# A change to a kernel

A Trainium2 kernel in Tile for eight cores. Each change is traced through the code before it is run; then its result is given, and at the end why.

## The inputs

From the reference program:

~~~python
D_MODEL = 1024
BATCH = 1
SEQ = 512
DEPTH = 1
GRID_W = 64
CTX_LEN = 256
RET_W = D_MODEL // 2
RET_HEADS = 4
RET_HEAD_DIM = RET_W // RET_HEADS
RET_CHUNK = 128
ROPE_BASE = 10000.0
ROPE_FREQS = RET_HEAD_DIM // 4
FNET_W = D_MODEL // 4
FNET_GROUPS = 4
FNET_GROUP_DIM = FNET_W // FNET_GROUPS
GMLP_W = D_MODEL // 4
GMLP_GROUPS = 4
GMLP_GROUP_DIM = GMLP_W // GMLP_GROUPS
GMLP_CHUNK = 128
N_BRANCH = 3
D_FF = 4 * D_MODEL
EPS = 1e-6
IN_W = 4 * RET_W + FNET_W + 2 * GMLP_W + N_BRANCH * D_MODEL
IN_SPLITS = (RET_W, 2 * RET_W, 3 * RET_W, 4 * RET_W, 4 * RET_W + FNET_W,
             4 * RET_W + FNET_W + GMLP_W, 4 * RET_W + FNET_W + 2 * GMLP_W)
kernel_name = "hybrid_retention_fourier_sgu_prefix_dit"
_first_inputs = setup_float32
_narrow_inputs = setup_float32
~~~

The reference program's inputs, by name, type and shape, before any split over the cores:

~~~text
x: bfloat16 [1, 512, 1024]
c: bfloat16 [1, 1024]
ctx: bfloat16 [1, 256, 1024]
c_ctx: bfloat16 [1024]
w_mod: bfloat16 [1, 1024, 6144]
b_mod: bfloat16 [1, 6144]
g_pre_mix: bfloat16 [1, 1024]
g_post_mix: bfloat16 [1, 1024]
g_pre_mlp: bfloat16 [1, 1024]
g_post_mlp: bfloat16 [1, 1024]
w_in: bfloat16 [1, 1024, 5888]
ret_decay_logit: bfloat16 [1, 2, 4]
sgu_w_s: bfloat16 [1, 4, 128, 128]
sgu_b_s: bfloat16 [1, 4, 128]
sgu_norm: bfloat16 [1, 256]
w_branch_a: bfloat16 [1, 512, 1024]
w_branch_b: bfloat16 [1, 256, 1024]
w_branch_c: bfloat16 [1, 256, 1024]
w_out: bfloat16 [1, 1024, 1024]
w_up: bfloat16 [1, 1024, 4096]
w_down: bfloat16 [1, 4096, 1024]
~~~

## The kernel

This version passes the check below.

~~~python
import numpy as np
import ml_dtypes
from concourse import mybir
import concourse.bass as bass
from concourse.masks import make_identity
BF = mybir.dt.bfloat16
F32 = mybir.dt.float32
ACT = mybir.ActivationFunctionType
ALU = mybir.AluOpType
AX = mybir.AxisListType
C8 = ("core_a", "core_b", "hbm")
GROUPS = [list(range(8))]
EPS = 1e-6
def input_shard_spec():
    ab = ("core_a", "core_b")
    return {
        "c": (None, C8),
        "c_ctx": (C8,),
        "w_mod": (None, C8, None),
        "ret_decay_logit": (None, None, ab),
        "sgu_w_s": (None, ab, None, None),
        "sgu_b_s": (None, ab, None),
        "sgu_norm": (None, ab),
        "w_branch_a": (None, None, C8),
        "w_branch_b": (None, None, C8),
        "w_branch_c": (None, None, C8),
        "w_out": (None, C8, None),
        "w_up": (None, None, C8),
        "w_down": (None, C8, None),
    }
def _tables():
    freqs = 10000.0 ** (-np.arange(32) / 32.0)
    shared = np.zeros((128, 400))
    fa = np.outer(freqs, np.arange(8))
    fb = np.outer(freqs, np.arange(64))
    for q in range(2):
        shared[64 * q:64 * q + 32, 0:8] = np.cos(fa)
        shared[64 * q:64 * q + 32, 8:16] = np.sin(fa)
        shared[64 * q + 32:64 * q + 64, 16:80] = np.cos(fb)
        shared[64 * q + 32:64 * q + 64, 80:144] = np.sin(fb)
    i = np.arange(64)
    shared[i + 64, 144 + i] = -1.0
    shared[i, 144 + i + 64] = 1.0
    jk = np.outer(i, i) * (2 * np.pi / 64)
    shared[0:64, 272:336] = np.cos(jk) / 8.0
    shared[0:64, 336:400] = -np.sin(jk) / 8.0
    per = np.zeros((2, 128, 778))
    p = np.arange(128)
    for half in range(2):
        for res in range(4):
            k = half * 256 + 4 * np.arange(64) + res
            th = (np.outer(p, k) % 512) * (2 * np.pi / 512)
            c, sn = np.cos(th) / np.sqrt(512.0), np.sin(th) / np.sqrt(512.0)
            per[half, :, res * 128:res * 128 + 128] = np.concatenate([c, sn], axis=1)
            if res == 1:
                per[half, :, 512:640] = np.concatenate([-sn, c], axis=1)
            if res == 3:
                per[half, :, 640:768] = np.concatenate([sn, -c], axis=1)
        per[half, :, 768:772] = shared[:, 4 * half:4 * half + 4]
        per[half, :, 772:776] = shared[:, 8 + 4 * half:12 + 4 * half]
        per[half, :, 776] = half * 256
    return shared.astype(ml_dtypes.bfloat16), per.astype(ml_dtypes.bfloat16)
def kernel(tc, ins, outs):
    nc = tc.nc
    V, S, P, T, Y = nc.vector, nc.scalar, nc.gpsimd, nc.tensor, nc.sync
    shared_np, per_np = _tables()
    shared_d = nc.inline_tensor(shared_np, name="shared_tab")
    per_d = nc.inline_tensor(per_np, name="percore_tab")
    from contextlib import ExitStack
    with ExitStack() as es:
        pool = es.enter_context(tc.sbuf_pool(name="sb", bufs=1))
        psp = es.enter_context(tc.psum_pool(name="ps", bufs=8))
        es.enter_context(tc.manual_schedule())
        def sb(shape, dt, name, tag=None):
            return pool.tile(shape, dt, name=name, tag=tag or name)
        cnt = [0]
        def bank(shape=(128, 512), dt=F32):
            cnt[0] += 1
            return psp.tile(list(shape), dt, name=f"bk{cnt[0]}", tag="bk")
        def after(later, earlier, reason="pace"):
            tc.add_manual_dep(later.ins, earlier.ins.name,
                              mybir.DependencyInfo(mybir.DependencyClass.Sync, mybir.DependencyReason.DATA), reason=reason)
        R1 = sb([128, 8, 32], F32, "R1")
        R2 = sb([128, 8, 32], F32, "R2")
        G = sb([128, 8, 512], BF, "G")
        RY = [[sb([128, 8, 128], BF, f"RY{a}{i}") for i in range(2)] for a in range(2)]
        H = [[sb([128, 8, 128], BF, f"H{a}{i}") for i in range(2)] for a in range(2)]
        RV = [[sb([128, 8, 128], BF, f"RV{a}{i}") for i in range(2)] for a in range(2)]
        OG = [sb([128, 8, 256], BF, f"OG{i}") for i in range(2)]
        cc = es.enter_context(tc.collective(
            replica_groups=GROUPS, sems=17,
            shared_outs=[R1[:], R2[:], G[:]] + [t[:] for z in (RY, H, RV) for w in z for t in w] + [o[:] for o in OG]))
        sems = list(cc.sems)
        def gather(dst, src):
            s = sems.pop(0)
            inc = cc.remote_dma_broadcast_einops(dst, src, remote_sem=s, repeat="R p f -> S p R f")
            cc.wait_inc(s, inc, acquire=[dst])
        def a2a(dst, src):
            s = sems.pop(0)
            inc = cc.remote_dma_broadcast_einops(dst, src, remote_sem=s, rearrange="R p S f -> S p R f")
            cc.wait_inc(s, inc, acquire=[dst])
        cT = sb([128, 2], BF, "cT")
        xs = sb([128, 4, 1024], BF, "xs", "xs_h")
        cs = sb([128, 2, 1024], BF, "cs", "cs_h")
        wm = sb([128, 6144], BF, "wm", "wm_dd")
        wk = sb([128, 8, 128], BF, "wk")
        wv = sb([128, 8, 128], BF, "wv")
        wq = sb([128, 8, 128], BF, "wq")
        wg = sb([128, 8, 128], BF, "wg")
        wfuv = sb([128, 8, 3, 64], BF, "wfuv")
        wgt = [sb([128, 8, 128], BF, f"wgt{i}") for i in range(3)]
        per = sb([128, 778], BF, "per")
        sh = sb([128, 400], BF, "sh")
        xo = sb([64, 1024], BF, "xo")
        wa = sb([128, 4, 128], BF, "wa")
        wbc = sb([128, 4, 128], BF, "wbc")
        wo = sb([128, 1024], BF, "wo")
        wup = sb([128, 8, 512], BF, "wup")
        wdn = sb([128, 4, 1024], BF, "wdn")
        xv = ins["x"][0].rearrange("(t p) d -> p t d", p=128)
        win = ins["w_in"][0].rearrange("(k p) n -> p k n", p=128)
        Y.dma_start(out=cT[:, 0:1], in_=ins["c"][0, :].rearrange("(p o) -> p o", o=1))
        S.dma_start(out=cT[:, 1:2], in_=ins["c_ctx"][:].rearrange("(p o) -> p o", o=1))
        wmd = S.dma_start(out=wm[:, 0:2048], in_=ins["w_mod"][0, :, 0:2048])
        S.preload_act_table_set("natural_log_exp_and_others")
        Y.dma_start(out=xs[:, 0, :], in_=xv[:, 0, :])
        for t in range(1, 4):
            Y.dma_start(out=xs[:, t, :], in_=xv[:, t, :])
        pid = Y.partition_id()
        hh = pid // 2
        half_ = pid % 2
        q_ = [wmd]
        def load(out, in_, win_=3, dep=None):
            d = Y.dma_start(out=out, in_=in_)
            if dep is not None:
                after(d, dep)
            elif len(q_) >= win_:
                after(d, q_[-win_])
            q_.append(d)
            return d
        base_b = sb([128, 1], BF, "base_b")
        Y.dma_start(out=base_b[:], in_=per_d[bass.ds(half_, 1), :, 776:777].rearrange("o p f -> p (o f)"))
        load(wk[:], win[:, :, bass.ds(hh * 128 + 512, 128)], dep=wmd)
        load(wv[:], win[:, :, bass.ds(hh * 128 + 1024, 128)])
        load(sh[:], shared_d[:])
        load(per[:], per_d[bass.ds(half_, 1)].rearrange("o p f -> p (o f)"))
        load(cs[:], ins["ctx"][0].rearrange("(t p) d -> p t d", p=128))
        load(wq[:], win[:, :, bass.ds(hh * 128, 128)])
        for b_ in range(3):
            load(wfuv[:, :, b_, :], win[:, :, bass.ds(hh * 64 + 2048 + 256 * b_, 64)])
        load(wg[:], win[:, :, bass.ds(hh * 128 + 1536, 128)])
        for i in range(3):
            load(wgt[i][:], win[:, :, bass.ds(pid * 128 + 2816 + 1024 * i, 128)])
        for a in range(2):
            load(xo[32 * a:32 * a + 32], ins["x"][0, bass.ds(pid * 32 + 256 * a, 32), :])
        load(wa[:], ins["w_branch_a"][0].rearrange("(k p) n -> p k n", p=128))
        load(wbc[0:64], ins["w_branch_b"][0].rearrange("(k p) n -> p k n", p=64))
        load(wbc[64:128], ins["w_branch_c"][0].rearrange("(k p) n -> p k n", p=64))
        load(wo[:], ins["w_out"][0])
        ident = sb([128, 128], BF, "ident")
        make_identity(nc, ident[:])
        vrow1 = sb([24, 128], BF, "vrow1")
        vrow2 = sb([56, 128], BF, "vrow2")
        bm = ins["b_mod"][0].rearrange("(j p) -> j p", p=128)
        P.dma_start(out=vrow1[0:16, :], in_=bm[0:16, :])
        P.dma_start(out=vrow1[16:24, :], in_=ins["g_pre_mix"][0].rearrange("(j p) -> j p", p=128))
        lgt = sb([128, 2], BF, "lgt")
        P.dma_start(out=lgt[:], in_=ins["ret_decay_logit"][0].rearrange("a b -> b a").broadcast_to([128, 2]))
        iot = sb([128, 640], F32, "iot", "iot_a")
        P.iota(iot[:], pattern=[[1, 640]], base=-384, channel_multiplier=-1, allow_small_or_imprecise_dtypes=True)
        wu = sb([128, 512], BF, "wu")
        V.memset(wu[:], 0.0)
        epst = sb([128, 1], F32, "epst")
        V.memset(epst[:], EPS)
        one_d = sb([128, 128], BF, "one_d")
        V.memset(one_d[:], 1.0 / 1024.0)
        one_h = sb([128, 128], BF, "one_h")
        V.memset(one_h[:], 1.0 / 128.0)
        ones = sb([128, 64], BF, "ones")
        V.memset(ones[:], 1.0)
        def rsq(out, in_, bias=None):
            if bias is None:
                S.activation(out=out, in_=in_, func=ACT.Ln)
            else:
                S.activation(out=out, in_=in_, func=ACT.Ln, bias=bias)
            S.activation(out=out, in_=out, func=ACT.Exp, scale=-0.5)
        WB = bank()
        def warm(n, w=512):
            for _ in range(n):
                T.matmul(WB[:, 0:w], lhsT=wu[:, 0:128], rhs=wu[:, 0:w], start=True, stop=True)
        vpid = V.partition_id()
        vhalf = vpid % 2
        ce = sb([128, 2], F32, "ce")
        cb = sb([128, 2], BF, "cb")
        s1 = sb([128, 32], F32, "s1")
        sA = sb([128, 6], F32, "sA")
        sB = sb([128, 6], F32, "sB")
        rr = sb([128, 6], F32, "rr")
        junk = sb([128, 512], BF, "junk")
        junk2 = sb([128, 512], BF, "junk2")
        xb = [None] * 4
        def src(t):
            return xs[:, t, :] if t < 4 else cs[:, t - 4, :]
        def squares(t):
            S.activation(out=junk[:], in_=src(t)[:, 0:512], func=ACT.Square, scale=1.0 / 32.0, accum_out=sA[:, t:t + 1])
            V.scalar_tensor_tensor(out=junk2[:], in0=src(t)[:, 512:1024], scalar=1.0 / 1024.0, in1=src(t)[:, 512:1024],
                                   op0=ALU.mult, op1=ALU.mult, accum_out=sB[:, t:t + 1])
        def rnorm(t):
            c = slice(t, t + 1)
            V.scalar_tensor_tensor(out=sA[:, c], in0=sA[:, c], scalar=EPS, in1=sB[:, c], op0=ALU.add, op1=ALU.add)
            S.activation(out=rr[:, c], in_=sA[:, c], func=ACT.Ln)
            S.activation(out=rr[:, c], in_=rr[:, c], func=ACT.Exp, scale=-0.5)
        def scale_t(t):
            for a in range(2):
                V.tensor_scalar(out=src(t)[:, a * 512:a * 512 + 512], in0=src(t)[:, a * 512:a * 512 + 512], scalar1=rr[:, t:t + 1],
                                scalar2=None, op0=ALU.mult)
        def trans(t):
            for k in range(8):
                T.transpose(xb[k // 2][:, k % 2, t * 128:t * 128 + 128], src(t)[:, k * 128:k * 128 + 128], ident[:])
        warm(8)
        S.activation(out=ce[:], in_=cT[:], func=ACT.Exp, scale=-1.0)
        V.tensor_scalar(out=ce[:], in0=ce[:], scalar1=1.0, scalar2=None, op0=ALU.add)
        V.reciprocal(out=ce[:], in_=ce[:])
        V.tensor_tensor(out=cb[:], in0=cT[:], in1=ce[:], op=ALU.mult)
        squares(0)
        pm = bank([128, 16, 2])
        for j in range(16):
            T.matmul(pm[:, j, :], lhsT=wm[:, j * 128:j * 128 + 128], rhs=cb[:], start=True, stop=True)
        rnorm(0)
        scale_t(0)
        S.copy(out=s1[:], in_=pm[:].rearrange("p a b -> p (a b)"))
        gather(R1[:], s1[:])
        for i in range(4):
            xb[i] = bank([128, 2, 512], BF)
        trans(0)
        squares(1)
        rnorm(1)
        lx = sb([128, 2], F32, "lx")
        la = sb([128, 2], F32, "la")
        lg = sb([128, 2], F32, "lg")
        squares(2)
        scale_t(1)
        squares(3)
        rnorm(2)
        rnorm(3)
        warm(2)
        trans(1)
        scale_t(2)
        V.tensor_scalar(out=lx[:], in0=lgt[:], scalar1=-1.0, scalar2=None, op0=ALU.mult)
        V.tensor_tensor(out=la[:], in0=lx[:], in1=lgt[:], op=ALU.min)
        scale_t(3)
        vp = bank([128, 80], BF)
        T.transpose(vp[:, 0:24], vrow1[:], ident[0:24, 0:24])
        vT = sb([128, 80], F32, "vT")
        S.copy(out=vT[:, 0:24], in_=vp[:, 0:24])
        S.activation(out=la[:], in_=la[:], func=ACT.Exp)
        S.activation(out=la[:], in_=la[:], func=ACT.Ln, bias=1.0)
        warm(1)
        trans(2)
        m1 = sb([128, 32], F32, "m1")
        V.tensor_reduce(out=m1[:], in_=R1[:].rearrange("p r f -> p f r"), axis=AX.X, op=ALU.add)
        m1v = m1[:].rearrange("p (a b) -> p a b", b=2)
        V.tensor_tensor(out=m1v, in0=m1v, in1=vT[:, 0:16].unsqueeze(2).broadcast_to([128, 16, 2]), op=ALU.add)
        V.scalar_tensor_tensor(out=m1v[:, 8:16, :], in0=m1v[:, 8:16, :], scalar=1.0,
                               in1=vT[:, 16:24].unsqueeze(2).broadcast_to([128, 8, 2]), op0=ALU.add, op1=ALU.mult)
        warm(1)
        trans(3)
        warm(2)
        hT = sb([128, 8, 512], BF, "hT")
        hcT = sb([128, 8, 256], BF, "hcT")
        hq = sb([128, 8, 256], BF, "hq")
        nlg = sb([128, 1], F32, "nlg")
        basef = sb([128, 1], F32, "basef")
        bf_ = sb([128, 1], F32, "bf_")
        bb_ = sb([128, 1], F32, "bb_")
        P.tensor_copy(out=basef[:], in_=base_b[:])
        P.tensor_scalar(out=lg[:], in0=lgt[:], scalar1=0.0, scalar2=None, op0=ALU.min)
        P.tensor_tensor(out=lg[:], in0=lg[:], in1=la[:], op=ALU.subtract)
        P.tensor_scalar(out=nlg[:], in0=lg[:, 1:2], scalar1=-1.0, scalar2=None, op0=ALU.mult)
        P.tensor_scalar(out=bf_[:], in0=basef[:], scalar1=256.0, scalar2=lg[:, 0:1], op0=ALU.add, op1=ALU.mult)
        P.tensor_scalar(out=bb_[:], in0=basef[:], scalar1=-512.0, scalar2=nlg[:], op0=ALU.add, op1=ALU.mult)
        def modul(dst, srcp, k, b, eng):
            if eng:
                V.tensor_scalar(out=dst, in0=srcp, scalar1=m1v[:, 8 + k, b:b + 1], scalar2=m1v[:, k, b:b + 1], op0=ALU.mult, op1=ALU.add)
            else:
                S.activation(out=dst, in_=srcp, func=ACT.Identity, scale=m1v[:, 8 + k, b:b + 1], bias=m1v[:, k, b:b + 1])
        KO = (0, 2, 1, 3, 6, 7, 4, 5)
        for k, e in ((2, 1), (0, 0), (3, 1), (1, 0), (6, 1), (4, 0), (7, 1), (5, 1)):
            modul(hT[:, k, :], xb[k // 2][:, k % 2, :], k, 0, e)
        KT = bank()
        VB = bank([128, 4, 128])
        for k in KO:
            T.matmul(KT[:], lhsT=wk[:, k, :], rhs=hT[:, k, :], start=(k == 0), stop=(k == 5))
        for k in range(8):
            for t in range(4):
                T.matmul(VB[:, t, :], lhsT=hT[:, k, t * 128:t * 128 + 128], rhs=wv[:, k, :],
                         start=(k == 0 and t == 0), stop=(k == 7), skip_group_check=True)
        cosT = sb([128, 8, 64], BF, "cosT")
        sinT = sb([128, 8, 64], BF, "sinT")
        def rope_tab(o, a, b0):
            P.tensor_tensor(out=o[:], in0=a.unsqueeze(2).broadcast_to([128, 8, 64]),
                            in1=sh[:, b0:b0 + 64].unsqueeze(1).broadcast_to([128, 8, 64]), op=ALU.add)
        rope_tab(cosT, sh[:, 0:8], 16)
        rope_tab(sinT, sh[:, 8:16], 80)
        ws = sb([128, 128], BF, "ws")
        P.dma_start(out=ws[:], in_=ins["sgu_w_s"][0, 0])
        gnr = sb([128, 64], BF, "gnr")
        P.dma_start(out=gnr[:], in_=ins["sgu_norm"][:].broadcast_to([128, 64]))
        bsc = sb([128, 1], BF, "bsc")
        P.dma_start(out=bsc[:], in_=ins["sgu_b_s"][0, 0].rearrange("(p o) -> p o", o=1))
        M = sb([128, 640], BF, "M")
        MC = sb([128, 384], BF, "MC")
        Dp = sb([128, 640], F32, "Dp", "z0")
        Dn = sb([128, 640], F32, "Dn", "z1")
        F1 = sb([128, 640], BF, "F1")
        F2 = sb([128, 640], BF, "F2")
        E1 = sb([128, 384], BF, "E1")
        E2 = sb([128, 384], BF, "E2")
        DK = 128.0 ** -0.5
        V.tensor_copy(out=hq[:], in_=hT[:, :, bass.ds(vhalf * 256, 256)])
        V.tensor_scalar(out=Dp[:], in0=iot[:], scalar1=basef[:], scalar2=0.0, op0=ALU.add, op1=ALU.max)
        V.tensor_scalar(out=Dn[:], in0=iot[:], scalar1=basef[:], scalar2=0.0, op0=ALU.add, op1=ALU.min)
        S.activation(out=E1[:], in_=iot[:, 256:640], func=ACT.Exp, scale=lg[:, 0:1], bias=bf_[:])
        S.activation(out=E2[:], in_=iot[:, 256:640], func=ACT.Exp, scale=nlg[:], bias=bb_[:])
        ks = sb([128, 512], BF, "ks")
        S.activation(out=ks[:], in_=KT[:], func=ACT.Copy, scale=DK)
        kr = sb([128, 512], BF, "kr")
        kt = sb([128, 512], BF, "kt")
        cosf = cosT[:].rearrange("p a b -> p (a b)")
        sinf = sinT[:].rearrange("p a b -> p (a b)")
        P.tensor_tensor(out=kr[:], in0=ks[:], in1=cosf, op=ALU.mult)
        rot = sh[:, 144:272]
        RK = bank()
        T.matmul(RK[:], lhsT=rot, rhs=ks[:], start=True, stop=True)
        squares(4)
        squares(5)
        S.activation(out=F1[:], in_=Dp[:], func=ACT.Exp, scale=lg[:, 0:1])
        V.scalar_tensor_tensor(out=sA[:, 4:6], in0=sA[:, 4:6], scalar=EPS, in1=sB[:, 4:6], op0=ALU.add, op1=ALU.add)
        rsq(rr[:, 4:6], sA[:, 4:6])
        S.activation(out=F2[:], in_=Dn[:], func=ACT.Exp, scale=nlg[:])
        scale_t(4)
        scale_t(5)
        V.tensor_tensor(out=kt[:], in0=RK[:], in1=sinf, op=ALU.mult)
        P.tensor_tensor(out=MC[:], in0=E1[:], in1=E2[:], op=ALU.add)
        P.tensor_tensor(out=kr[:], in0=kr[:], in1=kt[:], op=ALU.add)
        P.tensor_tensor(out=M[:], in0=F1[:], in1=F2[:], op=ALU.mult)
        bm2 = bm[16:48, :]
        P.dma_start(out=vrow2[0:32, :], in_=bm2)
        for j, nm in enumerate(["g_post_mix", "g_pre_mlp", "g_post_mlp"]):
            P.dma_start(out=vrow2[32 + 8 * j:40 + 8 * j, :], in_=ins[nm][0].rearrange("(j p) -> j p", p=128))
        QB = bank([128, 256])
        for k in range(8):
            T.matmul(QB[:], lhsT=wq[:, k, :], rhs=hq[:, k, :], start=(k == 0), stop=(k == 7))
        cbk = [bank([128, 4, 256], BF) for _ in range(2)]
        KC = (0, 4, 1, 5, 2, 6, 3, 7)
        for t in range(2):
            for k in KC:
                T.transpose(cbk[k // 4][:, k % 4, t * 128:t * 128 + 128], src(4 + t)[:, k * 128:k * 128 + 128], ident[:])
        qs = sb([128, 256], BF, "qs")
        S.copy(out=qs[:], in_=QB[:])
        vv = sb([128, 6, 128], BF, "vv")
        S.copy(out=vv[:, 0:4, :], in_=VB[:])
        for k in range(4):
            modul(hcT[:, k, :], cbk[0][:, k, :], k, 1, 0)
            modul(hcT[:, 4 + k, :], cbk[1][:, k, :], 4 + k, 1, 1)
        RQ = bank([128, 256])
        T.matmul(RQ[:], lhsT=rot, rhs=qs[:], start=True, stop=True)
        UB = bank([128, 256])
        for c in range(2):
            for k in range(8):
                T.matmul(UB[:, 128 * c:128 + 128 * c], lhsT=hq[:, k, c * 128:c * 128 + 128],
                         rhs=wfuv[:, k, 1:3, :].rearrange("p b n -> p (b n)"), start=(k == 0), stop=(k == 7))
        qr = sb([128, 256], BF, "qr")
        qt = sb([128, 256], BF, "qt")
        uvg = sb([128, 256], F32, "uvg")
        ux = sb([128, 256], F32, "ux")
        GC = 2.0 * 0.7978845608028654
        V.tensor_scalar(out=ux[:], in0=UB[:], scalar1=-8.0, scalar2=None, op0=ALU.max)
        V.scalar_tensor_tensor(out=uvg[:], in0=ux[:], scalar=GC * 0.044715, in1=ux[:], op0=ALU.mult, op1=ALU.mult)
        V.scalar_tensor_tensor(out=uvg[:], in0=uvg[:], scalar=GC, in1=ux[:], op0=ALU.add, op1=ALU.mult)
        S.activation(out=uvg[:], in_=uvg[:], func=ACT.Exp, scale=-1.0)
        S.activation(out=uvg[:], in_=uvg[:], func=ACT.Ln, bias=1.0)
        S.activation(out=uvg[:], in_=uvg[:], func=ACT.Exp, scale=-1.0)
        V.tensor_tensor(out=qr[:], in0=qs[:], in1=cosf[:, bass.ds(vhalf * 256, 256)], op=ALU.mult)
        V.tensor_tensor(out=qt[:], in0=RQ[:], in1=sinf[:, bass.ds(vhalf * 256, 256)], op=ALU.mult)
        V.tensor_tensor(out=qr[:], in0=qr[:], in1=qt[:], op=ALU.add)
        CB = bank([128, 4, 128])
        for k in KC:
            T.matmul(CB[:, 0:2, :].rearrange("p a b -> p (a b)"), lhsT=wk[:, k, :], rhs=hcT[:, k, :], start=(k == 0), stop=(k == 7),
                     skip_group_check=True)
            for t in range(2):
                T.matmul(CB[:, 2 + t, :], lhsT=hcT[:, k, t * 128:t * 128 + 128], rhs=wv[:, k, :],
                         start=False, stop=(k == 7), skip_group_check=True)
        kc = sb([128, 256], BF, "kc")
        S.activation(out=kc[:], in_=CB[:, 0:2, :].rearrange("p a b -> p (a b)"), func=ACT.Copy, scale=DK)
        S.copy(out=vv[:, 4:6, :], in_=CB[:, 2:4, :])
        pr = sb([128, 6, 256], BF, "pr")
        def scores(j2):
            b = bank([128, 2, 256])
            for jj in range(2):
                j = 2 * j2 + jj
                lhs = kr[:, j * 128:j * 128 + 128] if j < 4 else kc[:, (j - 4) * 128:(j - 4) * 128 + 128]
                T.matmul(b[:, jj, :], lhsT=lhs, rhs=qr[:], start=True, stop=True)
            return b
        def masked(j2, b):
            for jj in range(2):
                j = 2 * j2 + jj
                mk = M[:, 384 - 128 * j:640 - 128 * j] if j < 4 else MC[:, 128 - 128 * (j - 4):384 - 128 * (j - 4)]
                V.tensor_tensor(out=pr[:, j, :], in0=b[:, jj, :], in1=mk, op=ALU.mult)
        b0 = scores(0)
        b1 = scores(1)
        FB = bank([128, 4, 64])
        for t in range(4):
            for k in range(8):
                T.matmul(FB[:, t, :], lhsT=hT[:, k, t * 128:t * 128 + 128], rhs=wfuv[:, k, 0, :], start=(k == 0), stop=(k == 7))
        b2 = scores(2)
        V.tensor_tensor(out=uvg[:], in0=uvg[:], in1=ux[:], op=ALU.mult)
        uv = uvg[:].rearrange("p (c x n) -> p c x n", c=2, x=2)
        sv = sb([128, 2], F32, "sv")
        for c in range(2):
            V.scalar_tensor_tensor(out=junk2[:, 0:64], in0=uv[:, c, 1, :], scalar=1.0 / 64.0, in1=uv[:, c, 1, :],
                                   op0=ALU.mult, op1=ALU.mult, accum_out=sv[:, c:c + 1])
        masked(0, b0)
        rsq(sv[:], sv[:], epst[:])
        fs = sb([128, 4, 64], F32, "fs")
        fe = sb([128, 2, 64], F32, "fe")
        fd = sb([128, 2, 64], BF, "fd")
        f02 = sb([128, 2, 64], BF, "f02")
        S.copy(out=fs[:], in_=FB[:])
        vn = sb([128, 2, 64], BF, "vn")
        su = sb([128, 2, 64], BF, "su")
        for c in range(2):
            V.scalar_tensor_tensor(out=vn[:, c, :], in0=uv[:, c, 1, :], scalar=sv[:, c:c + 1], in1=gnr[:], op0=ALU.mult, op1=ALU.mult)
        P.tensor_tensor(out=fe[:], in0=fs[:, 0:2, :], in1=fs[:, 2:4, :], op=ALU.add)
        P.tensor_tensor(out=fd[:], in0=fs[:, 0:2, :], in1=fs[:, 2:4, :], op=ALU.subtract)
        P.tensor_tensor(out=f02[:, 0, :], in0=fe[:, 0, :], in1=fe[:, 1, :], op=ALU.add)
        P.tensor_tensor(out=f02[:, 1, :], in0=fe[:, 0, :], in1=fe[:, 1, :], op=ALU.subtract)
        masked(1, b1)
        masked(2, b2)
        wst = sb([128, 128], BF, "wst")
        bw = bank([128, 128], BF)
        T.transpose(bw[:], ws[:], ident[:])
        S.copy(out=wst[:], in_=bw[:])
        bscf = sb([128, 1], F32, "bscf")
        P.tensor_copy(out=bscf[:], in_=bsc[:])
        UG = bank([128, 256])
        for k in range(8):
            T.matmul(UG[:], lhsT=wg[:, k, :], rhs=hq[:, k, :], start=(k == 0), stop=(k == 7))
        SG = bank([128, 2, 64])
        for c in range(2):
            T.matmul(SG[:, c, :], lhsT=wst[:], rhs=vn[:, c, :], start=True, stop=True)
        OT = bank([128, 256])
        for j in range(6):
            T.matmul(OT[:], lhsT=vv[:, j, :], rhs=pr[:, j, :], start=(j == 0), stop=(j == 5))
        pk = sb([128, 512], BF, "pk")
        FP = bank([64, 4, 128])
        T.matmul(FP[:, 1, :], lhsT=fd[:, 0, :], rhs=per[:, 128:256], start=True, stop=False)
        T.matmul(FP[:, 1, :], lhsT=fd[:, 1, :], rhs=per[:, 512:640], start=False, stop=True)
        T.matmul(FP[:, 3, :], lhsT=fd[:, 0, :], rhs=per[:, 384:512], start=True, stop=False)
        T.matmul(FP[:, 3, :], lhsT=fd[:, 1, :], rhs=per[:, 640:768], start=False, stop=True)
        T.matmul(FP[:, 0, :], lhsT=f02[:, 0, :], rhs=per[:, 0:128], start=True, stop=True)
        T.matmul(FP[:, 2, :], lhsT=f02[:, 1, :], rhs=per[:, 256:384], start=True, stop=True)
        th = sb([128, 256], F32, "th")
        gx = sb([128, 256], F32, "gx")
        V.tensor_scalar(out=gx[:], in0=UG[:], scalar1=-40.0, scalar2=None, op0=ALU.max)
        S.activation(out=th[:], in_=gx[:], func=ACT.Exp, scale=-1.0)
        S.activation(out=th[:], in_=th[:], func=ACT.Ln, bias=1.0)
        osq = sb([128, 256], BF, "osq")
        S.activation(out=osq[:], in_=OT[:], func=ACT.Square)
        fp = sb([64, 4, 128], BF, "fp")
        S.copy(out=fp[:], in_=FP[:])
        MS = bank([128, 256])
        T.matmul(MS[:], lhsT=one_h[:], rhs=osq[:], start=True, stop=True)
        ST = bank([128, 256], BF)
        for c in range(2):
            V.scalar_tensor_tensor(out=su[:, c, :], in0=SG[:, c, :], scalar=bscf[:], in1=uv[:, c, 0, :], op0=ALU.add, op1=ALU.mult)
            T.transpose(ST[64:128, c * 128:c * 128 + 128], su[:, c, :], ident[:])
        FO = bank([64, 4, 64])
        T.matmul(FO[:], lhsT=sh[0:64, 272:336], rhs=fp[:, :, 0:64], start=True, stop=False)
        T.matmul(FO[:], lhsT=sh[0:64, 336:400], rhs=fp[:, :, 64:128], start=False, stop=True)
        def gate_mm(i):
            b = bank()
            for k in range(8):
                T.matmul(b[:], lhsT=wgt[i][:, k, :], rhs=hT[:, k, :], start=(k == 0), stop=(k == 7))
            return b
        gate0 = gate_mm(0)
        V.tensor_tensor(out=gx[:], in0=OT[:], in1=gx[:], op=ALU.mult)
        ro = sb([128, 256], F32, "ro")
        S.activation(out=ro[:], in_=MS[:], func=ACT.Ln, bias=epst[:])
        V.tensor_copy(out=pk[64:128, 256:512], in_=ST[64:128, :])
        V.scalar_tensor_tensor(out=th[:], in0=ro[:], scalar=0.5, in1=th[:], op0=ALU.mult, op1=ALU.add)
        S.activation(out=th[:], in_=th[:], func=ACT.Exp, scale=-1.0)
        S.copy(out=pk[0:64, 256:512].rearrange("p (j r) -> p r j", r=4), in_=FO[:])
        pkw = V.tensor_tensor(out=pk[:, 0:256], in0=gx[:], in1=th[:], op=ALU.mult)
        gather(G[:], pk[:])
        S.preload_act_table_set("gelu_apprx_tanh_and_others")
        load(wm[:, 2048:6144], ins["w_mod"][0, :, 2048:6144], dep=pkw)
        J = sb([128, 4, 32], F32, "J")
        for g in range(2):
            P.tensor_tensor(out=J[:, g, :], in0=ident[:, 64 * g:64 * g + 32], in1=ident[:, 64 * g + 32:64 * g + 64], op=ALU.add)
        P.tensor_tensor(out=J[:, 0, :], in0=J[:, 0, :], in1=J[:, 1, :], op=ALU.add)
        for g in range(1, 4):
            P.tensor_copy(out=J[:, g, :], in_=J[:, 0, :])
        gs = []
        for i in range(3):
            b = gate0 if i == 0 else gate_mm(i)
            g_ = sb([128, 512], BF, f"gs{i}")
            S.activation(out=g_[:], in_=b[:], func=ACT.Tanh, scale=0.5)
            V.tensor_scalar(out=g_[:], in0=g_[:], scalar1=0.5, scalar2=0.5, op0=ALU.mult, op1=ALU.add)
            gs.append(g_)
        b = bank([128, 8, 64], BF)
        for k in range(8):
            T.transpose(b[:, k, :], xo[:, k * 128:k * 128 + 128], ident[0:64, 0:64])
        xoT = sb([128, 8, 64], F32, "xoT")
        V.tensor_copy(out=xoT[:], in_=b[:])
        vp2 = bank([128, 56], BF)
        T.transpose(vp2[:], vrow2[:], ident[0:56, 0:56])
        S.copy(out=vT[:, 24:80], in_=vp2[:])
        ma = sb([128, 512], BF, "ma")
        mb = sb([128, 512], BF, "mb")
        mc = sb([128, 512], BF, "mc")
        bbs = sb([128, 512], BF, "bbs")
        bcs = sb([128, 512], BF, "bcs")
        mg = sb([128, 512], BF, "mg")
        ddy = [[sb([128, 8, 4, 32], BF, f"ddy{a}{pp}") for pp in range(2)] for a in range(2)]
        s2 = sb([128, 32], F32, "s2")
        br = []
        for a in range(2):
            BA, BB, BC = bank([128, 256]), bank([128, 256]), bank([128, 256])
            br.append(BA)
            cols = slice(a * 256, a * 256 + 256)
            for h in range(4):
                T.matmul(BB[:], lhsT=wbc[0:64, h, :], rhs=G[0:64, 2 * h + a, 256:512], start=(h == 0), stop=(h == 3))
                T.matmul(BC[:], lhsT=wbc[64:128, h, :], rhs=G[64:128, 2 * h + a, 256:512], start=(h == 0), stop=(h == 3))
            S.copy(out=bbs[:, cols], in_=BB[:])
            S.copy(out=bcs[:, cols], in_=BC[:])
            for h in range(4):
                T.matmul(BA[:], lhsT=wa[:, h, :], rhs=G[:, 2 * h + a, 0:256], start=(h == 0), stop=(h == 3))
            maw = V.tensor_tensor(out=ma[:, cols], in0=br[a][:], in1=gs[0][:, cols], op=ALU.mult)
            V.tensor_tensor(out=mb[:, cols], in0=bbs[:, cols], in1=gs[1][:, cols], op=ALU.mult)
            V.tensor_tensor(out=mc[:, cols], in0=bcs[:, cols], in1=gs[2][:, cols], op=ALU.mult)
            V.tensor_tensor(out=mb[:, cols], in0=mb[:, cols], in1=mc[:, cols], op=ALU.add)
            V.tensor_tensor(out=mg[:, cols], in0=ma[:, cols], in1=mb[:, cols], op=ALU.add)
        S.preload_act_table_set("natural_log_exp_and_others")
        def yproj(a):
            for pp in range(2):
                for q2 in range(2):
                    b = bank([128, 2, 8, 32])
                    for qq in range(2):
                        ct = 2 * (2 * q2 + qq) + pp
                        T.matmul(b[:, qq].rearrange("p s t -> p (s t)"), lhsT=wo[:, ct * 128:ct * 128 + 128], rhs=mg[:, a * 256:a * 256 + 256],
                                 start=True, stop=True)
                    dst = ddy[a][pp][:, :, 2 * q2:2 * q2 + 2, :].rearrange("p s q t -> p q s t")
                    if q2 == 0:
                        V.tensor_copy(out=dst, in_=b[:])
                    else:
                        yw = S.copy(out=dst, in_=b[:])
                a2a(RY[a][pp][:], ddy[a][pp][:].rearrange("p s q t -> p s (q t)"))
            return yw
        yproj(0)
        pm2 = bank([128, 32])
        for j in range(32):
            T.matmul(pm2[:, j:j + 1], lhsT=wm[:, 2048 + j * 128:2176 + j * 128], rhs=cb[:, 0:1], start=True, stop=True)
        S.copy(out=s2[:], in_=pm2[:])
        gather(R2[:], s2[:])
        s2w = yproj(1)
        load(wup[:], ins["w_up"][0].rearrange("(k p) n -> p k n", p=128), dep=s2w)
        m2 = sb([128, 32], F32, "m2")
        V.tensor_reduce(out=m2[:], in_=R2[:].rearrange("p r f -> p f r"), axis=AX.X, op=ALU.add)
        V.tensor_tensor(out=m2[:], in0=m2[:], in1=vT[:, 24:56], op=ALU.add)
        def nat(ap):
            return ap.rearrange("p (q b) -> p b q", b=2)
        def st(ap):
            return ap.rearrange("p (b q) -> p b q", b=2)
        gg1 = sb([128, 8], F32, "gg1")
        V.tensor_tensor(out=st(gg1[:]), in0=nat(m2[:, 0:8]), in1=nat(vT[:, 56:64]), op=ALU.mult)
        sc2 = sb([128, 8], F32, "sc2")
        V.scalar_tensor_tensor(out=st(sc2[:]), in0=nat(m2[:, 16:24]), scalar=1.0, in1=nat(vT[:, 64:72]), op0=ALU.add, op1=ALU.mult)
        sh2 = sb([128, 8], BF, "sh2")
        V.tensor_copy(out=sh2[:], in_=m2[:, 8:16])
        gg2 = sb([128, 8], F32, "gg2")
        V.tensor_tensor(out=gg2[:], in0=m2[:, 24:32], in1=vT[:, 72:80], op=ALU.mult)
        dg = sb([128, 8, 128], BF, "dg")
        for ct in range(8):
            P.tensor_scalar(out=dg[:, ct, :], in0=ident[:], scalar1=gg2[:, ct:ct + 1], scalar2=None, op0=ALU.mult)
        def bc_t(v, n):
            return v.unsqueeze(1).broadcast_to([128, n, 32])
        def bc_c(v):
            return v.unsqueeze(2).broadcast_to([128, v.shape[1], 32])
        def two(shape, dt, name):
            return [sb(shape, dt, f"{name}{a}") for a in range(2)]
        sq, sqx = two([128, 8, 32], BF, "sq"), two([128, 8, 32], BF, "sqx")
        yg, hx, x1b = two([128, 8, 32], BF, "yg"), two([128, 8, 32], BF, "hx"), two([128, 8, 32], BF, "x1b")
        x1 = two([128, 8, 32], F32, "x1")
        h2 = two([128, 8, 32], BF, "h2")
        re_, ry, rx = two([128, 32], F32, "re"), two([128, 32], BF, "ry"), two([128, 32], BF, "rx")
        MST = [None, None]
        def yfold(a):
            for pp in range(2):
                t4 = slice(4 * pp, 4 * pp + 4)
                YB = bank([128, 128])
                YBv = YB[:].rearrange("p (q t) -> p q t", q=4)
                for r in range(8):
                    T.matmul(YB[:], lhsT=ident[:], rhs=RY[a][pp][:, r, :], start=(r == 0), stop=(r == 7))
                S.activation(out=sq[a][:, t4, :], in_=YBv, func=ACT.Square)
                V.tensor_tensor(out=yg[a][:, t4, :], in0=YBv, in1=bc_c(gg1[:, t4]), op=ALU.mult)
        def ystat(a):
            MST[a] = bank([128, 2, 32])
            for sl in range(8):
                T.matmul(MST[a][:, 0, :], lhsT=one_d[:], rhs=sq[a][:, sl, :], start=(sl == 0), stop=(sl == 7))
            rsq_(MST[a][:, 0, :], ry[a], a)
        def rsq_(src_, dst, a):
            S.activation(out=re_[a][:], in_=src_, func=ACT.Ln, bias=epst[:])
            S.activation(out=dst[:], in_=re_[a][:], func=ACT.Exp, scale=-0.5)
        def resid(a):
            V.tensor_tensor(out=yg[a][:], in0=yg[a][:], in1=bc_t(ry[a][:], 8), op=ALU.mult)
            V.tensor_tensor(out=x1[a][:].rearrange("p (b q) t -> p b q t", b=2), in0=yg[a][:].rearrange("p (b q) t -> p b q t", b=2),
                            in1=xoT[:, :, 32 * a:32 * a + 32].rearrange("p (q b) t -> p b q t", b=2), op=ALU.add)
            S.activation(out=sqx[a][:], in_=x1[a][:], func=ACT.Square)
            P.tensor_copy(out=x1b[a][:], in_=x1[a][:])
            V.tensor_tensor(out=hx[a][:], in0=x1[a][:], in1=bc_c(sc2[:]), op=ALU.mult)
        def xstat(a):
            for sl in range(8):
                T.matmul(MST[a][:, 1, :], lhsT=one_d[:], rhs=sqx[a][:, sl, :], start=(sl == 0), stop=(sl == 7))
            rsq_(MST[a][:, 1, :], rx[a], a)
        def send(a):
            for pp in range(2):
                t4 = slice(4 * pp, 4 * pp + 4)
                w = V.tensor_tensor(out=h2[a][:, t4, :], in0=hx[a][:, t4, :], in1=bc_t(rx[a][:], 4), op=ALU.mult)
                gather(H[a][pp][:], h2[a][:, t4, :].rearrange("p q t -> p (q t)"))
            return w
        yfold(0)
        ystat(0)
        yfold(1)
        resid(0)
        ystat(1)
        xstat(0)
        resid(1)
        send(0)
        xstat(1)
        lasth = send(1)
        load(wdn[:], ins["w_down"][0].rearrange("(k p) n -> p k n", p=128), dep=lasth)
        ubp = bank([128, 4])
        for f in range(4):
            for k in range(8):
                T.matmul(ubp[:, f:f + 1], lhsT=wup[:, k, f * 128:f * 128 + 128], rhs=sh2[:, k:k + 1], start=(k == 0), stop=(k == 7))
        ub = sb([128, 4], F32, "ub")
        S.copy(out=ub[:], in_=ubp[:])
        GB = bank([128, 256])
        for pp in range(2):
            for q in range(4):
                T.matmul(GB[32 * q:32 * q + 32, pp * 128:pp * 128 + 128], lhsT=ones[:, 0:32], rhs=dg[:, 2 * q + pp, :], start=True, stop=True)
        grow = sb([128, 256], BF, "grow")
        S.copy(out=grow[:], in_=GB[:])
        ar = sb([128, 2, 4, 256], BF, "ar")
        aa = sb([128, 2, 4, 256], BF, "aa")
        def up(a):
            UPB = [bank([128, 2, 256]) for _ in range(2)]
            for pp in range(2):
                for q in range(4):
                    for f in range(4):
                        T.matmul(UPB[f // 2][:, f % 2, :], lhsT=wup[:, 2 * q + pp, f * 128:f * 128 + 128],
                                 rhs=H[a][pp][:, :, 32 * q:32 * q + 32], start=(pp == 0 and q == 0 and f % 2 == 0),
                                 stop=(pp == 1 and q == 3), skip_group_check=True)
            for f in range(4):
                S.activation(out=ar[:, a, f, :], in_=UPB[f // 2][:, f % 2, :], func=ACT.Relu, bias=ub[:, f:f + 1])
                V.tensor_tensor(out=aa[:, a, f, :], in0=ar[:, a, f, :], in1=ar[:, a, f, :], op=ALU.mult)
        dda = [[sb([128, 8, 4, 32], BF, f"dda{a}{pp}", f"ddy{a}{pp}") for pp in range(2)] for a in range(2)]
        ssz = sb([128, 2, 2], F32, "ssz")
        sz1 = sb([128, 2], F32, "sz1")
        gz_ = two([128, 256], F32, "gz")
        x1t = two([128, 256], BF, "x1t")
        rze = sb([128, 2], F32, "rze")
        rz = sb([128, 2], F32, "rz")
        oo = two([128, 256], BF, "oo")
        def down(a, pp, q2):
            b = bank([128, 2, 8, 32])
            for qq in range(2):
                ct = 2 * (2 * q2 + qq) + pp
                for f in range(4):
                    T.matmul(b[:, qq].rearrange("p s t -> p (s t)"), lhsT=wdn[:, f, ct * 128:ct * 128 + 128], rhs=aa[:, a, f, :],
                             start=(f == 0), stop=(f == 3))
            dst = dda[a][pp][:, :, 2 * q2:2 * q2 + 2, :].rearrange("p s q t -> p q s t")
            if q2 == 0:
                V.tensor_copy(out=dst, in_=b[:])
            else:
                S.copy(out=dst, in_=b[:])
                a2a(RV[a][pp][:], dda[a][pp][:].rearrange("p s q t -> p s (q t)"))
        def fold(a, pp):
            Y2 = bank([128, 128])
            for r in range(8):
                for q in range(4):
                    T.matmul(Y2[32 * q:32 * q + 32, :], lhsT=RV[a][pp][:, r, 32 * q:32 * q + 32], rhs=ident[:], start=(r == 0), stop=(r == 7))
            S.activation(out=junk[:, 0:128], in_=Y2[:], func=ACT.Square, scale=1.0 / 32.0, accum_out=ssz[:, a, pp:pp + 1])
            V.tensor_tensor(out=gz_[a][:, pp * 128:pp * 128 + 128], in0=Y2[:], in1=grow[:, pp * 128:pp * 128 + 128], op=ALU.mult)
        def residt(a):
            XT = bank([128, 256], BF)
            for pp in range(2):
                for q in range(4):
                    T.transpose(XT[32 * q:32 * q + 32, pp * 128:pp * 128 + 128], x1b[a][:, 4 * pp + q, :], ident[:])
            V.tensor_copy(out=x1t[a][:], in_=XT[:])
        def zstat(a):
            V.tensor_tensor(out=sz1[:, a:a + 1], in0=ssz[:, a, 0:1], in1=ssz[:, a, 1:2], op=ALU.add)
            ZB = bank([128, 1])
            T.matmul(ZB[:], lhsT=J[:].rearrange("p a b -> p (a b)"), rhs=sz1[:, a:a + 1], start=True, stop=True)
            S.activation(out=rze[:, a:a + 1], in_=ZB[:], func=ACT.Ln, bias=epst[:])
            S.activation(out=rz[:, a:a + 1], in_=rze[:, a:a + 1], func=ACT.Exp, scale=-0.5)
        def fin(a):
            V.scalar_tensor_tensor(out=oo[a][:], in0=gz_[a][:], scalar=rz[:, a:a + 1], in1=x1t[a][:], op0=ALU.mult, op1=ALU.add)
            gather(OG[a][:], oo[a][:])
            for q in range(4):
                (Y if a == 0 or q % 2 == 0 else S).dma_start(
                    out=outs[0][0, 256 * a:256 * a + 256, 256 * q:256 * q + 256].rearrange("(r t) n -> t r n", t=32),
                    in_=OG[a][32 * q:32 * q + 32])
        residt(0)
        residt(1)
        up(0)
        up(1)
        for pp in range(2):
            for q2 in range(2):
                down(0, pp, q2)
        down(1, 0, 0)
        down(1, 0, 1)
        fold(0, 0)
        down(1, 1, 0)
        fold(0, 1)
        down(1, 1, 1)
        zstat(0)
        fin(0)
        fold(1, 0)
        fold(1, 1)
        zstat(1)
        fin(1)
~~~

## The check

Each version is built for the chip and then run in the instruction-level simulator with its race detector on. The run must end, and the outputs must be finite and agree with the reference within bounds. A version can fail by a data race, a semaphore race, a deadlock, NaN or inf, wrong values, a read of memory that it has not written, or a refusal by the build. The simulator fills memory that was never written with NaN and refuses most reads of bytes that still belong to an earlier tile. Tile gives a tile its slot at its first write; tiles of one tag take their slots in the order in which the code first writes them, while other ready work may be reordered; a deadlock over slots is found when the kernel is built. The race detector takes semaphore waits and drains, with what follows from them, as order. Queue order serves between TensorE's matmuls and transposes, except in the row-tile case below; on another engine it does not order a compute instruction's write after an earlier compute instruction's read, whatever the distance. It also counts as data races, when nothing orders them, two engines on one PSUM bank and 32-partition quadrant, reads included; two matmuls from different row tiles of one tiling mode into one bank and quadrant; and two Pool instructions in which different Q7 cores both read or both write the same 16 partitions, the cores being counted from each operand's start partition. A wait on an engine's compute instruction covers its earlier compute instructions. Most reads of SBUF or PSUM bytes last written under another tensor's name are refused, padding included.

## Change 1, to the kernel above

~~~diff
--- before.py
+++ after.py
@@ -217,7 +217,7 @@
         def trans(t):
             for k in range(8):
                 T.transpose(xb[k // 2][:, k % 2, t * 128:t * 128 + 128], src(t)[:, k * 128:k * 128 + 128], ident[:])
-        warm(8)
+        warm(12)
         S.activation(out=ce[:], in_=cT[:], func=ACT.Exp, scale=-1.0)
         V.tensor_scalar(out=ce[:], in0=ce[:], scalar1=1.0, scalar2=None, op0=ALU.add)
         V.reciprocal(out=ce[:], in_=ce[:])
@@ -243,7 +243,7 @@
         squares(3)
         rnorm(2)
         rnorm(3)
-        warm(2)
+        warm(3)
         trans(1)
         scale_t(2)
         V.tensor_scalar(out=lx[:], in0=lgt[:], scalar1=-1.0, scalar2=None, op0=ALU.mult)
@@ -255,7 +255,7 @@
         S.copy(out=vT[:, 0:24], in_=vp[:, 0:24])
         S.activation(out=la[:], in_=la[:], func=ACT.Exp)
         S.activation(out=la[:], in_=la[:], func=ACT.Ln, bias=1.0)
-        warm(1)
+        warm(2)
         trans(2)
         m1 = sb([128, 32], F32, "m1")
         V.tensor_reduce(out=m1[:], in_=R1[:].rearrange("p r f -> p f r"), axis=AX.X, op=ALU.add)
@@ -318,10 +318,9 @@
         E2 = sb([128, 384], BF, "E2")
         DK = 128.0 ** -0.5
         V.tensor_copy(out=hq[:], in_=hT[:, :, bass.ds(vhalf * 256, 256)])
-        V.tensor_scalar(out=Dp[:], in0=iot[:], scalar1=basef[:], scalar2=0.0, op0=ALU.add, op1=ALU.max)
-        V.tensor_scalar(out=Dn[:], in0=iot[:], scalar1=basef[:], scalar2=0.0, op0=ALU.add, op1=ALU.min)
         S.activation(out=E1[:], in_=iot[:, 256:640], func=ACT.Exp, scale=lg[:, 0:1], bias=bf_[:])
-        S.activation(out=E2[:], in_=iot[:, 256:640], func=ACT.Exp, scale=nlg[:], bias=bb_[:])
+        squares(4)
+        squares(5)
         ks = sb([128, 512], BF, "ks")
         S.activation(out=ks[:], in_=KT[:], func=ACT.Copy, scale=DK)
         kr = sb([128, 512], BF, "kr")
@@ -332,22 +331,18 @@
         rot = sh[:, 144:272]
         RK = bank()
         T.matmul(RK[:], lhsT=rot, rhs=ks[:], start=True, stop=True)
-        squares(4)
-        squares(5)
-        S.activation(out=F1[:], in_=Dp[:], func=ACT.Exp, scale=lg[:, 0:1])
         V.scalar_tensor_tensor(out=sA[:, 4:6], in0=sA[:, 4:6], scalar=EPS, in1=sB[:, 4:6], op0=ALU.add, op1=ALU.add)
         rsq(rr[:, 4:6], sA[:, 4:6])
-        S.activation(out=F2[:], in_=Dn[:], func=ACT.Exp, scale=nlg[:])
+        V.tensor_scalar(out=Dp[:], in0=iot[:], scalar1=basef[:], scalar2=0.0, op0=ALU.add, op1=ALU.max)
+        V.tensor_scalar(out=Dn[:], in0=iot[:], scalar1=basef[:], scalar2=0.0, op0=ALU.add, op1=ALU.min)
+        S.activation(out=E2[:], in_=iot[:, 256:640], func=ACT.Exp, scale=nlg[:], bias=bb_[:])
+        S.activation(out=F1[:], in_=Dp[:], func=ACT.Exp, scale=lg[:, 0:1])
         scale_t(4)
         scale_t(5)
         V.tensor_tensor(out=kt[:], in0=RK[:], in1=sinf, op=ALU.mult)
         P.tensor_tensor(out=MC[:], in0=E1[:], in1=E2[:], op=ALU.add)
         P.tensor_tensor(out=kr[:], in0=kr[:], in1=kt[:], op=ALU.add)
         P.tensor_tensor(out=M[:], in0=F1[:], in1=F2[:], op=ALU.mult)
-        bm2 = bm[16:48, :]
-        P.dma_start(out=vrow2[0:32, :], in_=bm2)
-        for j, nm in enumerate(["g_post_mix", "g_pre_mlp", "g_post_mlp"]):
-            P.dma_start(out=vrow2[32 + 8 * j:40 + 8 * j, :], in_=ins[nm][0].rearrange("(j p) -> j p", p=128))
         QB = bank([128, 256])
         for k in range(8):
             T.matmul(QB[:], lhsT=wq[:, k, :], rhs=hq[:, k, :], start=(k == 0), stop=(k == 7))
@@ -358,11 +353,12 @@
                 T.transpose(cbk[k // 4][:, k % 4, t * 128:t * 128 + 128], src(4 + t)[:, k * 128:k * 128 + 128], ident[:])
         qs = sb([128, 256], BF, "qs")
         S.copy(out=qs[:], in_=QB[:])
-        vv = sb([128, 6, 128], BF, "vv")
-        S.copy(out=vv[:, 0:4, :], in_=VB[:])
         for k in range(4):
             modul(hcT[:, k, :], cbk[0][:, k, :], k, 1, 0)
             modul(hcT[:, 4 + k, :], cbk[1][:, k, :], 4 + k, 1, 1)
+        S.activation(out=F2[:], in_=Dn[:], func=ACT.Exp, scale=nlg[:])
+        vv = sb([128, 6, 128], BF, "vv")
+        S.copy(out=vv[:, 0:4, :], in_=VB[:])
         RQ = bank([128, 256])
         T.matmul(RQ[:], lhsT=rot, rhs=qs[:], start=True, stop=True)
         UB = bank([128, 256])
@@ -420,7 +416,10 @@
         for c in range(2):
             V.scalar_tensor_tensor(out=junk2[:, 0:64], in0=uv[:, c, 1, :], scalar=1.0 / 64.0, in1=uv[:, c, 1, :],
                                    op0=ALU.mult, op1=ALU.mult, accum_out=sv[:, c:c + 1])
-        masked(0, b0)
+        b0s = sb([128, 2, 256], BF, "b0s", "cosT")
+        S.copy(out=b0s[:], in_=b0[:])
+        for jj in range(2):
+            P.tensor_tensor(out=pr[:, jj, :], in0=b0s[:, jj, :], in1=M[:, 384 - 128 * jj:640 - 128 * jj], op=ALU.mult)
         rsq(sv[:], sv[:], epst[:])
         fs = sb([128, 4, 64], F32, "fs")
         fe = sb([128, 2, 64], F32, "fe")
@@ -436,7 +435,6 @@
         P.tensor_tensor(out=f02[:, 0, :], in0=fe[:, 0, :], in1=fe[:, 1, :], op=ALU.add)
         P.tensor_tensor(out=f02[:, 1, :], in0=fe[:, 0, :], in1=fe[:, 1, :], op=ALU.subtract)
         masked(1, b1)
-        masked(2, b2)
         wst = sb([128, 128], BF, "wst")
         bw = bank([128, 128], BF)
         T.transpose(bw[:], ws[:], ident[:])
@@ -446,6 +444,10 @@
         UG = bank([128, 256])
         for k in range(8):
             T.matmul(UG[:], lhsT=wg[:, k, :], rhs=hq[:, k, :], start=(k == 0), stop=(k == 7))
+        th = sb([128, 256], F32, "th")
+        gx = sb([128, 256], F32, "gx")
+        V.tensor_scalar(out=gx[:], in0=UG[:], scalar1=-40.0, scalar2=None, op0=ALU.max)
+        masked(2, b2)
         SG = bank([128, 2, 64])
         for c in range(2):
             T.matmul(SG[:, c, :], lhsT=wst[:], rhs=vn[:, c, :], start=True, stop=True)
@@ -460,9 +462,6 @@
         T.matmul(FP[:, 3, :], lhsT=fd[:, 1, :], rhs=per[:, 640:768], start=False, stop=True)
         T.matmul(FP[:, 0, :], lhsT=f02[:, 0, :], rhs=per[:, 0:128], start=True, stop=True)
         T.matmul(FP[:, 2, :], lhsT=f02[:, 1, :], rhs=per[:, 256:384], start=True, stop=True)
-        th = sb([128, 256], F32, "th")
-        gx = sb([128, 256], F32, "gx")
-        V.tensor_scalar(out=gx[:], in0=UG[:], scalar1=-40.0, scalar2=None, op0=ALU.max)
         S.activation(out=th[:], in_=gx[:], func=ACT.Exp, scale=-1.0)
         S.activation(out=th[:], in_=th[:], func=ACT.Ln, bias=1.0)
         osq = sb([128, 256], BF, "osq")
@@ -493,8 +492,10 @@
         S.copy(out=pk[0:64, 256:512].rearrange("p (j r) -> p r j", r=4), in_=FO[:])
         pkw = V.tensor_tensor(out=pk[:, 0:256], in0=gx[:], in1=th[:], op=ALU.mult)
         gather(G[:], pk[:])
-        S.preload_act_table_set("gelu_apprx_tanh_and_others")
         load(wm[:, 2048:6144], ins["w_mod"][0, :, 2048:6144], dep=pkw)
+        P.dma_start(out=vrow2[0:32, :], in_=bm[16:48, :])
+        for j, nm in enumerate(["g_post_mix", "g_pre_mlp", "g_post_mlp"]):
+            P.dma_start(out=vrow2[32 + 8 * j:40 + 8 * j, :], in_=ins[nm][0].rearrange("(j p) -> j p", p=128))
         J = sb([128, 4, 32], F32, "J")
         for g in range(2):
             P.tensor_tensor(out=J[:, g, :], in0=ident[:, 64 * g:64 * g + 32], in1=ident[:, 64 * g + 32:64 * g + 64], op=ALU.add)
@@ -505,43 +506,42 @@
         for i in range(3):
             b = gate0 if i == 0 else gate_mm(i)
             g_ = sb([128, 512], BF, f"gs{i}")
-            S.activation(out=g_[:], in_=b[:], func=ACT.Tanh, scale=0.5)
-            V.tensor_scalar(out=g_[:], in0=g_[:], scalar1=0.5, scalar2=0.5, op0=ALU.mult, op1=ALU.add)
+            gz = sb([128, 512], F32, f"gzz{i}", "gzz")
+            V.tensor_scalar(out=gz[:], in0=b[:], scalar1=-40.0, scalar2=None, op0=ALU.max)
+            S.activation(out=gz[:], in_=gz[:], func=ACT.Exp, scale=-1.0)
+            S.activation(out=gz[:], in_=gz[:], func=ACT.Ln, bias=1.0)
+            S.activation(out=g_[:], in_=gz[:], func=ACT.Exp, scale=-1.0)
             gs.append(g_)
         b = bank([128, 8, 64], BF)
         for k in range(8):
             T.transpose(b[:, k, :], xo[:, k * 128:k * 128 + 128], ident[0:64, 0:64])
         xoT = sb([128, 8, 64], F32, "xoT")
-        V.tensor_copy(out=xoT[:], in_=b[:])
+        bxo = b
         vp2 = bank([128, 56], BF)
         T.transpose(vp2[:], vrow2[:], ident[0:56, 0:56])
-        S.copy(out=vT[:, 24:80], in_=vp2[:])
         ma = sb([128, 512], BF, "ma")
         mb = sb([128, 512], BF, "mb")
         mc = sb([128, 512], BF, "mc")
-        bbs = sb([128, 512], BF, "bbs")
-        bcs = sb([128, 512], BF, "bcs")
         mg = sb([128, 512], BF, "mg")
         ddy = [[sb([128, 8, 4, 32], BF, f"ddy{a}{pp}") for pp in range(2)] for a in range(2)]
         s2 = sb([128, 32], F32, "s2")
-        br = []
+        brs = []
         for a in range(2):
             BA, BB, BC = bank([128, 256]), bank([128, 256]), bank([128, 256])
-            br.append(BA)
+            brs.append((BA, BB, BC))
             cols = slice(a * 256, a * 256 + 256)
             for h in range(4):
                 T.matmul(BB[:], lhsT=wbc[0:64, h, :], rhs=G[0:64, 2 * h + a, 256:512], start=(h == 0), stop=(h == 3))
                 T.matmul(BC[:], lhsT=wbc[64:128, h, :], rhs=G[64:128, 2 * h + a, 256:512], start=(h == 0), stop=(h == 3))
-            S.copy(out=bbs[:, cols], in_=BB[:])
-            S.copy(out=bcs[:, cols], in_=BC[:])
             for h in range(4):
                 T.matmul(BA[:], lhsT=wa[:, h, :], rhs=G[:, 2 * h + a, 0:256], start=(h == 0), stop=(h == 3))
-            maw = V.tensor_tensor(out=ma[:, cols], in0=br[a][:], in1=gs[0][:, cols], op=ALU.mult)
-            V.tensor_tensor(out=mb[:, cols], in0=bbs[:, cols], in1=gs[1][:, cols], op=ALU.mult)
-            V.tensor_tensor(out=mc[:, cols], in0=bcs[:, cols], in1=gs[2][:, cols], op=ALU.mult)
-            V.tensor_tensor(out=mb[:, cols], in0=mb[:, cols], in1=mc[:, cols], op=ALU.add)
-            V.tensor_tensor(out=mg[:, cols], in0=ma[:, cols], in1=mb[:, cols], op=ALU.add)
-        S.preload_act_table_set("natural_log_exp_and_others")
+            V.tensor_tensor(out=mb[:, cols], in0=BB[:], in1=gs[1][:, cols], op=ALU.mult)
+            V.tensor_tensor(out=ma[:, cols], in0=BA[:], in1=gs[0][:, cols], op=ALU.mult)
+            V.tensor_tensor(out=mb[:, cols], in0=mb[:, cols], in1=ma[:, cols], op=ALU.add)
+        for a in range(2):
+            cols = slice(a * 256, a * 256 + 256)
+            V.tensor_tensor(out=mc[:, cols], in0=brs[a][2][:], in1=gs[2][:, cols], op=ALU.mult)
+            V.tensor_tensor(out=mg[:, cols], in0=mb[:, cols], in1=mc[:, cols], op=ALU.add)
         def yproj(a):
             for pp in range(2):
                 for q2 in range(2):
@@ -564,6 +564,8 @@
         S.copy(out=s2[:], in_=pm2[:])
         gather(R2[:], s2[:])
         s2w = yproj(1)
+        S.copy(out=vT[:, 24:80], in_=vp2[:])
+        V.tensor_copy(out=xoT[:], in_=bxo[:])
         load(wup[:], ins["w_up"][0].rearrange("(k p) n -> p k n", p=128), dep=s2w)
         m2 = sb([128, 32], F32, "m2")
         V.tensor_reduce(out=m2[:], in_=R2[:].rearrange("p r f -> p f r"), axis=AX.X, op=ALU.add)
@@ -603,7 +605,12 @@
                 for r in range(8):
                     T.matmul(YB[:], lhsT=ident[:], rhs=RY[a][pp][:, r, :], start=(r == 0), stop=(r == 7))
                 S.activation(out=sq[a][:, t4, :], in_=YBv, func=ACT.Square)
-                V.tensor_tensor(out=yg[a][:, t4, :], in0=YBv, in1=bc_c(gg1[:, t4]), op=ALU.mult)
+                ybs.append((a, t4, YBv))
+        def ygain(a):
+            for a_, t4, YBv in ybs:
+                if a_ == a:
+                    V.tensor_tensor(out=yg[a][:, t4, :], in0=YBv, in1=bc_c(gg1[:, t4]), op=ALU.mult)
+        ybs = []
         def ystat(a):
             MST[a] = bank([128, 2, 32])
             for sl in range(8):
@@ -631,12 +638,16 @@
             return w
         yfold(0)
         ystat(0)
+        ygain(0)
         yfold(1)
         resid(0)
         ystat(1)
+        ygain(1)
         xstat(0)
+        warm(2)
+        send(0)
         resid(1)
-        send(0)
+        warm(2)
         xstat(1)
         lasth = send(1)
         load(wdn[:], ins["w_down"][0].rearrange("(k p) n -> p k n", p=128), dep=lasth)
~~~

### Trace

1. The hunks, in the diff's order.
- `warm(12)`, `warm(3)`, `warm(2)`: more matmuls into bank tile `WB`.
- `Dp`/`Dn` writes and the `E2` write move later; `squares(4)`, `squares(5)` move earlier.
- `F1` goes after `E2`; `F2` leaves this place; the `vrow2` DMAs leave.
- `F2` and the `vv[:, 0:4]` copy are put after the `modul(hcT...)` loop.
- `masked(0, b0)` becomes an ACT copy to `b0s` (tag `cosT`) plus two Pool multiplies into `pr`.
- `masked(2, b2)`, `th`, `gx` are reordered around `UG`.
- The gelu table preload goes; `vrow2` DMAs come after the `G` gather.
- Gates use max/Exp/Ln/Exp through `gz` (tag `gzz`, one slot); `bxo` and `vp2` are read later; `brs` keeps `BC` banks; `bbs`, `bcs` go.
- `xoT` and `vT[:, 24:80]` are written after `yproj(1)`.
- `ygain` splits from `yfold`; two `warm(2)` calls are added at the sends, and `send(0)` precedes `resid(1)`.

2. Warm calls and banks. `psp` has `bufs=8`, one tag. `WB` was last written near `trans(3)`; now its last write is the second `warm(2)`, just before `xstat(1)`. Does one bank held that long leave more than eight live in code order? At `trans(0)` to `trans(3)`: `WB`, `xb` four, `vp`: 6. At `cbk`: `WB`, `VB`, `QB`, two `cbk`: 5. At the scores: `WB`, `b0`, `b1`, `FB`, `b2`: 5. At `gate0`: `WB`, `SG`, `OT`, `MS`, `ST`, `FO`, `gate0`: 7. In the branch loop, a=0 reaches `WB`, `bxo`, `vp2`, `BB0`, `BC0`, `BA0`: 6. The vector multiplies into `mb` and `ma` free `BB0` and `BA0` before a=1. Then `WB`, `bxo`, `vp2`, `BC0`, `BB1`, `BC1`, `BA1`: 7. At the fold: `WB`, `MST[0]`, two `YB`, `MST[1]`: 5. Slots come from a free pool, so eight suffice.

3. `Dp`, `Dn`, `E1`, `E2`. The new order is `E1`, squares, `ks`, `kr` multiply, `RK`, `sA`, `rsq`, `Dp`, `Dn`, `E2`, `F1`. `F1` reads `Dp`, written two vector lines above on the page. `MC` reads `E1` and `E2`, both written earlier. `squares(4)` needs only `cs`, loaded long before, and its `sA[:, 4:6]`, `sB[:, 4:6]` outputs precede the add. These places close.

4. `F2` and `M`. Where does `F2` get its bytes before `M` is formed? The text after the change, in order:
   `S.activation(out=F1[:], in_=Dp[:], func=ACT.Exp, scale=lg[:, 0:1])`
   `scale_t(4)`, `scale_t(5)`, `kt`, `MC`, `kr`
   `P.tensor_tensor(out=M[:], in0=F1[:], in1=F2[:], op=ALU.mult)`
   then `QB`, the `cbk` transposes, `qs`, the `modul(hcT...)` loop, and only then
   `S.activation(out=F2[:], in_=Dn[:], func=ACT.Exp, scale=nlg[:])`.
   The `M` line is unchanged context in the hunk that removes the old `F2` line, and no second `M` line follows.

5. Is there any earlier writer of `F2`? The tile is `F2 = sb([128, 640], BF, "F2")`, tag `F2`, used by no other tile. The only write is the moved one. Dependencies are tracked from the code's order of accesses, so the Pool multiply has no writer of `F2` to wait on. The ACT write that comes later instead becomes a write after that read. No rearrangement can put it first: `tc.manual_schedule()` is entered and the recorded edge runs from read to write. On every schedule the multiply reads 640 bf16 columns in 128 partitions that were never written. `F2` does not even have a slot at that point, because a slot is given at the first write. The suspicion leads to a failure.

6. What would follow if the read were let through: `M` would hold NaN, `pr` for j 0 to 3 would take NaN through the `M[:, 384 - 128 * j:640 - 128 * j]` slices, and `OT` and `pk` after them. The read itself comes first.

7. `b0s`. Tag `cosT` has one slot; `cosT` is 8 x 64 bf16, 1024 bytes a partition, and `b0s` is 2 x 256 bf16, also 1024. `cosT` was last read by the `qr` multiply, earlier in the code. The ACT copy fills all of `b0s` before Pool reads it. Pool then reads SBUF only, so the Trainium skill's PSUM page, by which GpSimd cannot reach PSUM, is respected. All operands start at partition 0, so each Q7 core keeps its own partitions.

8. `vrow2` and the late copies. Its four DMAs cover rows 0 to 55 and precede the `vp2` transpose in code. `vT[:, 24:80]` is copied before `m2` and `gg1` read it; `xoT` before `resid(0)`. Closed.

9. Gates. `gz` of trip i is read last by the Exp into `g_`; trip i+1's vector write to the one `gzz` slot waits on that release, and ACT can reach it without needing the later trip. -40 gives exp(40), about 2.4e17, finite. The vector multiplies into `mb`, `ma`, `mc` each take one PSUM input and one SBUF input, which the PSUM page's limit of one PSUM tensor input allows. Closed.

10. Tail. `ybs = []` runs before the first `yfold`. `ygain(0)` precedes `resid(0)`, `ygain(1)` precedes `resid(1)`. `send(0)` uses `hx[0]` and `rx[0]`, both written by `resid(0)` and `xstat(0)`. `YB` is read by ACT and by Vector, but within one tile, where Tile serialises a same-bank pair. Nothing open here.

11. Weighing. Banks, tags, the Pool multiplies and the tail all close. The certain fault is the multiply into `M`, which reads `F2` ahead of its only write on every schedule. It is met as a read of memory never written; NaN would only be its consequence, and an unordered race is not its shape since the read-to-write edge is recorded. The forecast is a refusal or report of the unwritten read.

Verdict before the run: it reads memory that it has not written, or goes out of bounds (chance of passing: 3 in 100).

### Result

The version read memory that it had not written, or went out of bounds.

~~~text
concourse.bass_interp.WorkerFailure: Worker process crashed during simulation: 1 (exit code 1), 2 (exit code 1), 3 (exit code 1), 4 (exit code 1), 5 (exit code 1), 6 (exit code 1), 7 (exit code 1), 8 (exit code 1)
Worker 1 raised RuntimeError: Attempt to read data for sbuf tensor F2_408 (id: 84) accessed memory that's uninitialized
(The other workers' errors are in this exception's `raised`, and on stderr.)
~~~

## Trying a fix

Steps 4 and 5 found this fault. The message's uninitialized sbuf tensor `F2_408` is tile `F2`, read by the Pool multiply into `M`. That multiply has to follow the Exp into `F2`; moving it keeps the change's deferral of `F2` behind the `modul` loop.

~~~diff
--- before.py
+++ after.py
@@ -343,5 +343,4 @@
         P.tensor_tensor(out=MC[:], in0=E1[:], in1=E2[:], op=ALU.add)
         P.tensor_tensor(out=kr[:], in0=kr[:], in1=kt[:], op=ALU.add)
-        P.tensor_tensor(out=M[:], in0=F1[:], in1=F2[:], op=ALU.mult)
         QB = bank([128, 256])
         for k in range(8):
@@ -358,4 +357,5 @@
             modul(hcT[:, 4 + k, :], cbk[1][:, k, :], 4 + k, 1, 1)
         S.activation(out=F2[:], in_=Dn[:], func=ACT.Exp, scale=nlg[:])
+        P.tensor_tensor(out=M[:], in0=F1[:], in1=F2[:], op=ALU.mult)
         vv = sb([128, 6, 128], BF, "vv")
         S.copy(out=vv[:, 0:4, :], in_=VB[:])
~~~

The multiply now has `F1` and `F2` fully written before it, and Tile records both dependencies. `M` is first read by the `b0s` multiplies and `masked(1, b1)`, later in the code. No Pool instruction stands between the old and new places, so Pool's order stays the same, and no tile or bank is added. The remaining risk is a second fault in the late bank reads or the reordered tail that the crash hid; the bank counts found none. Chance of passing: 88 in 100.

The patched version passed the check.

The run confirms that with the `M` multiply behind its writer the check passes, and that the late bank reads and the reordered tail hid no second fault there; the patched version was not run on a chip. The patch cures the fault and adds no more order than `M` needs. It gives up no part of the change. The other place to mend was `F2`, back above the multiply, which would give up its deferral.

## Why change 1 failed

Tile builds dependencies from the accesses in the order in which the code makes them, so a read written above a tile's only write gets no wait on it, and the write can only be ordered after that read. In the starting kernel the Exp into `F2` stood before `scale_t(4)`, ahead of the multiply.

A chip would be harmed: it would multiply by whatever bytes lay there. The code settles that; no chip run was made.

The trace in hindsight. The forecast before the change's run was right, and steps 4 and 5 decided it; they hold. Step 7's "All operands start at partition 0, so each Q7 core keeps its own partitions" holds too, since `b0s`, `M` and `pr` all start at 0. Step 2 is false in one count: at `gate0` it lists `SG`, whose last read, by the multiplies into `su`, stands above `FO` and `gate0`, so 6 banks are live in code order there, not 7; its conclusion that eight suffice is unharmed. Step 5's clause on the slot rests on the stated first-write rule. The first result settles the doubt about `F2`. The patched version, which keeps the other places of the change, bears out the closings of steps 2, 3 and 7 to 10 in the simulator. The trace named no second fault, and the run showed none.

To carry over. When a change moves a write later or a read earlier in a Tile kernel, find in code order every read that needs the bytes of that write and check that each still comes after it, since a read placed first gets no wait on it.
